# A change to a kernel

A Trainium2 kernel in raw Bass. Each change is traced through the code before it is run; then its result is given, and at the end why.

## The inputs

From the reference program:

~~~python
D_MODEL = 2048
BATCH = 1
SEQ = 256
DEPTH = 2
CHUNK = 64
Q_BLOCK = 128
NORM_EPS = 1e-6
A_HEADS = 8
A_HEAD_DIM = 128
IDX_HEADS = 16
IDX_DIM = 64
TOPK_MAX = 256
POOL_WINDOWS = (2, 4, 8, 16)
POOL_GROUP = 256
POOL_WIDTH = POOL_GROUP * len(POOL_WINDOWS)
C_HEADS = 8
Q_LORA = 512
KV_LORA = 256
QK_NOPE = 128
QK_ROPE = 64
V_HEAD = 128
ROPE_THETA = 10000.0
LRU_WIDTH = 1024
LRU_BLOCKS = 8
LRU_CONV = 4
LRU_C = 8.0
D_FF = 4096
FFN_CONV = 3
A_WIDTH = A_HEADS * A_HEAD_DIM
AB_IN = 3 * A_WIDTH + IDX_HEADS * IDX_DIM + IDX_DIM + IDX_HEADS + POOL_WIDTH
AB_OUT = A_WIDTH + POOL_WIDTH
CD_IN = Q_LORA + KV_LORA + QK_ROPE + 2 * LRU_WIDTH
CD_OUT = C_HEADS * V_HEAD + LRU_WIDTH
N_EVEN = (DEPTH + 1) // 2
N_ODD = DEPTH // 2
D_MIX = D_MODEL
N_GROUPS = 4
GROUP_W = D_MIX // N_GROUPS
HEAD_DIM = 128
N_HEADS = GROUP_W // HEAD_DIM
DIFF_QK_DIM = HEAD_DIM // 2
MOBA_BLOCK = 256
MOBA_TOPK = 3
MOBA_Q_CHUNK = 64
GLA_DK = HEAD_DIM // 2
GLA_DV = HEAD_DIM
GLA_RANK = 16
def setup_inputs(seed=0):
    out = dict(first_inputs(seed))
    for name, value in second_inputs(seed + 1).items():
        if name != "x":
            out[name + "_2"] = value
    return out
def setup_inputs(seed=0):
    import zlib
    import numpy as np
    out = dict(_drawn_inputs(seed))
    spreads = {}
    factors = {'q_norm_g': 4.454,
     'kv_norm_g': 3.309,
     'lru_ba': 5.176,
     'norm_g_2': 4.965,
     'fox_fb_2': 64.0,
     'diff_lam_2': 8.0,
     'diff_norm_g_2': 8.0,
     'gla_ba_2': 7.293,
     'gla_norm_g_2': 8.0,
     'final_norm_g_2': 7.681}
    for name, (base, spread) in spreads.items():
        noise = np.random.default_rng([zlib.crc32(name.encode()), seed]).standard_normal(out[name].shape)
        drawn = base * np.exp(spread * noise) if base else spread * noise
        out[name] = jnp.asarray(drawn.astype(out[name].dtype))
    for name, factor in factors.items():
        out[name] = (out[name] * factor).astype(out[name].dtype)
    return out
~~~

## The kernel

This version passes the check below. Parts that the changes do not touch are left out, as marked.

~~~python
import concourse.bass as bass
from concourse import mybir
from contextlib import ExitStack
import numpy as np
P = 128
T = 256
KT = 16
D_MODEL = KT * P
UB = 8
RAW = 4
SPLIT = 4
BANKS = 4
# ... lines 13 to 17 left out
VEC = [("mix_pre", 32), ("mix_post", 32), ("ffn_pre", 32), ("ffn_post", 32), ("norm2", 32), ("final", 16),
# ... lines 19 to 21 left out
TAB = [("ident", 128), ("ones", 256), ("chunk", 256), ("causal", 256), ("diff_cos", 256), ("diff_sin", 256),
# ... lines 23 to 25 left out
    at, out = 0, {}
# ... lines 27 to 31 left out
VO, TO = offsets(VEC), offsets(TAB)
AB_QI, AB_MISC, AB_Q, AB_K, AB_U, AB_V = 0, 8, 9, 17, 25, 33
AB_POOL, AB_SEL, AB_ACC, AB_KI = 42, 58, 60, 62
CD_CQ, CD_CKV, CD_KR, CD_XL, CD_YG = 0, 4, 6, 7, 15
# ... lines 36 to 46 stand in the diff
        self.norm_in = norm_in
        self.run = run
        self.meet = meet
        self.index_scores = index_scores
        self.top_k = top_k
        self.attend = attend
        self.pool = pool
# ... lines 54 to 63 stand in the diff
def program(nc, xT, pos, w, vec, tab, out, n_units):
# ... lines 65 to 67 left out
    with ctx:
# ... lines 69 to 72 left out
        BIG = sb("BIG", [P, 64, T])
        X = sb("X", [P, KT, T])
        HHI, HLO = sb("HHI", [P, KT, T], f32r), sb("HLO", [P, KT, T], f32r)
        M = sb("M", [P, KT, T])
        RING = [sb(f"RING{s}", [P, UB * P]) for s in range(RAW)]
        WHI = [sb(f"WHI{s}", [P, UB, P], f32r) for s in range(SPLIT)]
        WLO = [sb(f"WLO{s}", [P, UB, P], f32r) for s in range(SPLIT)]
        V = sb("V", [P, VO["all"]])
        TB = sb("TB", [P, TO["all"]])
        TM = sb("TM", [P, 12, T])
        SMALL = sb("SMALL", [P, 64])
        POS = sb("POS", [P, T], i32)
        BANK = [ctx.enter_context(nc.psum_tensor(f"BANK{b}", [P, 512], f32)) for b in range(8)]
        sems = {}
        def sem(name):
            if name not in sems:
                sems[name] = ctx.enter_context(nc.semaphore(name))
            return sems[name]
        def vcol(name, c):
            return V[:, bass.ds(c + VO[name], 1)]
        def tcol(name, n, at=0):
            return TB[:, TO[name] + at:TO[name] + at + n]
        ident, ones = tcol("ident", P), tcol("ones", P)
        def step_no(counts, name, n=1):
            counts[name] = counts.get(name, 0) + n
            return counts[name]
        class Run:
            def __init__(self, n, blocks, form, src, kind, dst=0, last=False):
                self.n, self.blocks, self.form, self.src = n, blocks, form, src
                self.kind, self.dst, self.last = kind, dst, last
                self.units = n * blocks // UB
        FFN = {l: [Run(64, KT, "f", "H", "ffn", l), Run(16, FF_T, "f", "HID", "m")] for l in (0, 1)}
# ... lines 105 to 111 stand in the diff
            e.load_tables()
# ... lines 113 to 148 left out
            for l in (0, 1):
                if l:
                    e.square_sum_x()
                e.rstd(D_MODEL)
# ... lines 153 to 176 stand in the diff
            e.square_sum_x()
            e.rstd(D_MODEL)
            e.finish()
# ... lines 180 to 212 left out
        NEG_MAX, SUMS, RECIPS, NEG_LAM, LAM_E, TOP8, LRU_C, FOX_F, SM = 0, 4, 8, 12, 14, 16, 24, 32, 40
        def small(at, n=1):
            return SMALL[:, at:at + n]
# ... lines 216 to 224 left out
        KN_RUN = Short(8, 2, "f", lambda m, k: BIGR[:, CD_NHI + 4 + k, :], lambda m, k: BIGR[:, CD_NLO + 4 + k, :])
# ... lines 226 to 234 stand in the diff
        QQ = M[:, 6:8, :]
        KK = M[:, 8:12, :].rearrange("p (r i) t -> p r i t", r=2)
        ST = BIG[:, GLA_ST:GLA_ST + 8, :].rearrange("p (h s) t -> p h s t", h=4)
# ... lines 238 to 241 left out
        def meet(eng, me, c):
            n = step_no(c, "meet")
            eng.drain().then_inc(sem(f"{me}_met"), 1)
# ... lines 245 to 251 stand in the diff
            if full > 1:
                with eng.Fori(1, full) as i:
                    for j in range(BANKS):
# ... lines 255 to 260 stand in the diff
            return at
# ... lines 262 to 265 left out
        def _(sp):
# ... lines 267 to 282 left out
        def _(pe):
            c = {}
            mm = nc.tensor.matmul
            def product(form, bank, s, kk, hi, lo, start, stop):
                if form == "f":
                    parts = [(WHI, hi), (WHI, lo), (WLO, hi)]
# ... lines 289 to 291 left out
                for t in (0, 1):
                    for n, (wt, x) in enumerate([(WHI, hi), (WLO, hi), (WHI, lo)]):
# ... lines 294 to 300 stand in the diff
                      (lambda k: (BIGR[:, k, :], BIGR[:, FF_T + k, :]))
                if r.src == "HID":
                    pe.wait_ge(sem("hid_lo"), step_no(c, "hid", FF_T))
                def step(i, j):
                    o = i * BANKS + (o0 + j)
                    if not isinstance(i, int) or o >= BANKS:
                        pe.wait_ge(sem("bank_free"), o - (BANKS - 1))
                    for h in range(upo):
                        at = u0 + j * upo + h
                        pe.wait_ge(sem("lo_done"), i * (BANKS * upo) + (at + 1))
                        for kk in range(UB):
                            k = h * UB + kk
                            if c.get("normed") is not None and isinstance(i, int) and i == 0 and j == 0:
                                pe.wait_ge(sem("normed_lo"), c["normed"] + k + 1)
# ... lines 315 to 321 stand in the diff
                for m in range(r.n):
                    pe.wait_ge(sem("bank_free"), o0 + m - (BANKS - 1))
# ... lines 324 to 336 left out
            def post_norm(name, l):
# ... lines 338 to 343 left out
            def index_scores():
# ... lines 345 to 352 left out
            def top_k():
                pe.wait_ge(sem("selected"), 2)
            def attend(kind, l=0):
# ... lines 356 to 361 left out
                for n in range(N + 2):
                    if n < N:
# ... lines 364 to 366 left out
                        for j in range(a.sets):
                            parts = a.operands(h, t, j)
# ... lines 369 to 381 left out
                    if 0 <= n - 2 < N and a.items[n - 2][1] == 1:
                        h, _ = a.items[n - 2]
# ... lines 384 to 389 left out
            def lru():
                pe.wait_ge(sem("conv_split"), 8)
                short(LRU_RUN)
            def rope(tiles):
                for n, (k, rot, _, _) in enumerate(tiles):
                    g = step_no(c, "rope") - 1
# ... lines 396 to 401 stand in the diff
                square_sum(2)
                pe.wait_ge(sem("normed_lo"), step_no(c, "norm_tiles", 6))
                short(Q_RUN)
# ... lines 405 to 440 stand in the diff
                        ti, par = h // 2, h % 2
# ... lines 442 to 453 left out
                                          start=True, stop=True)
# ... lines 455 to 478 stand in the diff
            A = nc.scalar.activation
# ... lines 480 to 487 left out
            def load_tables():
                act.dma_start(X[:, :, :], xT).then_inc(sem("tables"), 16)
                act.dma_start(V[:, :], vec).then_inc(sem("tables"), 16)
                act.dma_start(TB[:, :], tab).then_inc(sem("tables"), 16)
                act.dma_start(POS[:, :], pos).then_inc(sem("tables"), 16)
# ... lines 493 to 499 stand in the diff
                if r.kind == "m":
# ... lines 501 to 505 left out
                def step(i, j):
# ... lines 507 to 512 left out
                        A(BIG[:, i * BANKS + (r.dst + j), :], bank[:, 0:T], ACT.Copy).then_inc(sem("bank_free"), 1)
                    elif r.kind == "v":
                        A(tokens(r.dst, r.n)[:, :, bass.ds(i * (BANKS * P) + j * P, P)],
                          bank[:, 0:T].rearrange("p (s c) -> p s c", s=2), ACT.Copy).then_inc(sem("bank_free"), 1)
                    elif r.kind == "m":
                        if least(i) * BANKS + g0 + j >= 4:
                            act.wait_ge(sem("sq_added"), i * BANKS + (g0 + j - 3))
                        A(TM[:, j, :], bank[:, 0:T], ACT.Square).then_inc(sem("sq_done"), 1)
                        A(M[:, i * BANKS + j, :], bank[:, 0:T], ACT.Copy).then_inc(sem("bank_free"), 1)
                    high(u0 + SPLIT + j * upo + upo - 1, i, per)
                    if r.kind == "ffn" and j % 2:
                        pair = i * 2 + (p0 + j // 2)
                        act.wait_ge(sem("bank_free"), i * BANKS + (o0 + j + 1))
# ... lines 526 to 532 stand in the diff
                    act.wait_ge(sem("short_out"), step_no(c, "short_out"))
                    leave(m, BANK[(o0 + m) % BANKS])
                    if r.ends_unit(m):
                        high(u0 + SPLIT + ((m + 1) * r.blocks // UB - 1), 0, 0)
            def square_sum(n, x, new=None):
                for k in range(n):
                    if new:
                        act.wait_ge(sem(new), step_no(c, new))
# ... lines 541 to 554 left out
            def post_norm(name, l):
# ... lines 556 to 558 left out
            def index_scores():
# ... lines 560 to 566 left out
            def attend(kind, l=0):
# ... lines 568 to 571 left out
                for n in range(N + 3):
# ... lines 573 to 589 left out
                    if 0 <= n - 2 < N and a.items[n - 2][1] == 1 and kind != "diff":
                        h, _ = a.items[n - 2]
# ... lines 592 to 598 left out
            def lru():
# ... lines 600 to 609 left out
                        .then_inc(sem("bank_free"), 1)
# ... lines 611 to 619 left out
            def mla():
# ... lines 621 to 626 left out
                copy_to = lambda at: lambda m, bank: A(big(at + m), bank[:, 0:T], ACT.Copy).then_inc(sem("bank_free"), 1)
                short(Q_RUN, copy_to(CD_QN))
                short(KN_RUN, copy_to(CD_KN))
                short(KV_RUN, lambda m, bank: A(tokens(CD_V, 8)[:, :, m * P:(m + 1) * P],
                                                bank[:, 0:T].rearrange("p (s c) -> p s c", s=2), ACT.Copy)
                      .then_inc(sem("bank_free"), 1))
# ... lines 633 to 676 stand in the diff
            v = nc.vector
            TT, TS, STT = v.tensor_tensor, v.tensor_scalar, v.scalar_tensor_tensor
            def then(ins):
                ins.then_inc(sem("dve_step"), 1)
                dve.wait_ge(sem("dve_step"), step_no(c, "dve_step"))
            def low(at, i, per):
# ... lines 683 to 685 left out
                TT(WLO[at % SPLIT][:, :, :], RING[at % RAW][:, :].rearrange("p (k n) -> p k n", k=UB),
                   WHI[at % SPLIT][:, :, :].bitcast(f32), ALU.subtract).then_inc(sem("lo_done"), 1)
            def load_tables():
# ... lines 689 to 695 stand in the diff
                if r.kind == "ffn":
                    p0 = c.get("pairs", 0)
                    c["pairs"] = p0 + r.n // 2
                    f0 = 2 * p0
                def step(i, j):
                    bank = BANK[(o0 + j) % BANKS]
                    for h in range(upo - 1):
                        low(u0 + SPLIT + j * upo + h, i, per)
                    if r.kind in ("add", "ffn"):
                        dve.wait_ge(sem("unit_used"), i * per + (u0 + (j + 1) * upo))
                    if r.kind == "add":
                        x = X[:, i * BANKS + j, :]
                        TT(x, x, bank[:, 0:T], ALU.add).then_inc(sem("bank_free"), 1)
                    if r.kind == "ffn":
                        if j % 2 == 0 and least(i) * 2 + p0 + j // 2 >= 2:
                            dve.wait_ge(sem("gated"), i * 2 + (p0 + j // 2 - 1))
                        z, wc = TM[:, j, :], lambda k: vcol("ffn_w", i * BANKS + (192 * r.dst + 64 * k + j))
                        TS(z, bank[:, 0:T], wc(2), vcol("ffn_b", i * BANKS + (64 * r.dst + j)), ALU.mult, ALU.add)\
                            .then_inc(sem("conv"), 1)
                        dve.wait_ge(sem("conv"), i * (2 * BANKS) + (2 * (f0 + j) + 1))
                        STT(z[:, 1:T], bank[:, 0:T - 1], wc(1), z[:, 1:T], ALU.mult, ALU.add).then_inc(sem("conv"), 1)
                        dve.wait_ge(sem("conv"), i * (2 * BANKS) + (2 * (f0 + j) + 2))
# ... lines 718 to 724 stand in the diff
                    if leave:
# ... lines 726 to 753 left out
            def post_norm(name, l):
# ... lines 755 to 760 left out
            def index_scores():
# ... lines 762 to 848 left out
                        .then_inc(sem("bank_free"), 1)
                short(POOL_RUN, leave)
            def lru():
# ... lines 852 to 877 left out
                dve.wait_ge(sem("bank_free"), c["output"])
# ... lines 879 to 895 left out
                TT(M[:, 0:8, :], M[:, 0:8, :], BIG[:, CD_YG:CD_YG + 8, :], ALU.mult).then_inc(sem("lru_out"), 1)
                dve.wait_ge(sem("lru_hi"), 1)
                TT(HLO[:, 8:16, :], M[:, 0:8, :], HHI[:, 8:16, :].bitcast(f32), ALU.subtract)
            def rope(tiles):
                for n, (k, rot, cos, sin) in enumerate(tiles):
                    g = step_no(c, "rope")
                    dve.wait_ge(sem("rope_done"), g)
# ... lines 903 to 908 stand in the diff
                rstd(512)
# ... lines 910 to 921 left out
                for k, (r, turn) in enumerate(((TM[:, 6, :], 0.0), (TM[:, 7, :], 0.25))):
# ... lines 923 to 929 left out
                    then(TS(r, r, 2 * np.pi * turn, None, ALU.add))
                    last = TS(r, r, 3.1415925, -3.1415925, ALU.min, ALU.max)
# ... lines 932 to 979 stand in the diff
                for half in (0, 1):
                    last = TS(M[:, 4 + 2 * half:6 + 2 * half, :].rearrange("p a b -> p (a b)"), BANK[5 + half][:, :],
                              1.0 / P, EPS, ALU.mult, ALU.add)
                last.then_inc(sem("head_mean"), 1)
                dve.wait_ge(sem("head_root"), n)
# ... lines 985 to 995 stand in the diff
                masks = tcol("gla_mask", 192).rearrange("p (l t) -> p l t", l=6)
                n0 = 9 * l
                for n, B in enumerate(LEVELS):
                    if B:
# ... lines 1000 to 1003 left out
                        TT(e[:, 1], ref, even, ALU.subtract).then_inc(sem("decays"), 1)
# ... lines 1005 to 1012 left out
                    else:
                        v.tensor_copy(QQ, q)
                        for par in (0, 1):
# ... lines 1016 to 1021 stand in the diff
                    elif B == 64:
                        sc = BANK[5][0:64, :].rearrange("p (h m t) -> p h m t", h=4, m=2)
# ... lines 1024 to 1026 left out
                    elif B == 32:
                        sc = BANK[6][:, 0:256].rearrange("p (h m t) -> p h m t", h=4, m=2)
                        for m in range(4):
                            r = 64 * (m % 2)
                            last = v.tensor_copy(ST[r:r + 32, :, m // 2, 64 * m + 32:64 * m + 64], sc[r:r + 32, :, m // 2, :])
# ... lines 1032 to 1038 stand in the diff
                            then(TT(DIAG, DIAG, DIAG_NEW, ALU.add))
                d = DIAG.rearrange("p (h s t) -> p h s t", h=4, s=2)
                for j in range(8):
# ... lines 1042 to 1050 stand in the diff
                        .then_inc(sem("final"), 1)
# ... lines 1052 to 1059 stand in the diff
            c = {}
            g = nc.gpsimd
# ... lines 1062 to 1068 stand in the diff
                    def step(i, j):
                        pool.wait_ge(sem("sq_done"), i * BANKS + (g0 + j + 1))
                        if isinstance(i, int) and i == 0 and j == 0:
                            g.tensor_copy(TM[:, 4, :], TM[:, 0, :]).then_inc(sem("sq_added"), 1)
                        else:
                            pool.wait_ge(sem("sq_added"), i * BANKS + (g0 + j))
                            g.tensor_tensor(TM[:, 4, :], TM[:, 4, :], TM[:, j, :], ALU.add).then_inc(sem("sq_added"), 1)
                    groups(pool, r, step)
                if r.kind == "ffn":
                    p0 = c.get("pairs", 0)
                    c["pairs"] = p0 + r.n // 2
                    def step(i, j):
                        if j % 2 == 0:
                            return
                        k = j // 2
                        done = i * 2 + (p0 + k + 1)
                        pool.wait_ge(sem("gelu_done"), done)
                        a = TM[:, 6 + k, :]
                        g.tensor_tensor(a, TM[:, 4 + k, :], TM[:, j, :], ALU.mult).then_inc(sem("gated"), 1)
                        pool.wait_ge(sem("gated"), done)
                        g.tensor_copy(BIGR[:, i * 2 + k, :], a).then_inc(sem("hid_hi"), 1)
                        pool.wait_ge(sem("hid_hi"), done)
                        g.tensor_tensor(BIGR[:, i * 2 + (FF_T + k), :], a, BIGR[:, i * 2 + k, :].bitcast(f32), ALU.subtract)\
                            .then_inc(sem("hid_lo"), 1)
                    groups(pool, r, step)
            def index_scores():
# ... lines 1095 to 1114 left out
            def attend(kind, l=0):
                if kind == "diff":
                    k = BIG[:, Z_DK:Z_DK + 4, :]
                    g.memset(M[64:128, 8:12, :], 0.0)
                    g.memset(M[0:64, 12:16, :], 0.0)
# ... lines 1120 to 1125 stand in the diff
            nothing = lambda *a, **k: None
            schedule(Engine(
# ... lines 1128 to 1134 stand in the diff
def stream(a):
    K, N = a.shape
    b = a.reshape(K // P, P, N // P, P).transpose(2, 0, 1, 3).reshape(-1, UB, P, P)
    return b.transpose(0, 2, 1, 3).reshape(-1, P, UB * P)
def turn(half, dim):
    r = np.zeros((P, P), np.float32)
    for at in range(0, P, dim):
# ... lines 1142 to 1145 left out
def rope_tables(dim, rot, theta):
# ... lines 1147 to 1149 left out
    for at in range(0, P, dim):
        for half in (0, 1):
            rows = slice(at + half * rot // 2, at + (half + 1) * rot // 2)
            cos[rows], sin[rows] = np.cos(ang).T, np.sin(ang).T
    return cos, sin
def tables():
# ... lines 1156 to 1171 left out
    rows = np.zeros((P, 4, P), np.float32)
# ... lines 1173 to 1175 left out
    return np.concatenate([np.asarray(t[n], np.float32) for n, _ in TAB], 1)
def parameters(i):
    def rows(a, at=0):
# ... lines 1179 to 1194 left out
    return np.concatenate([v[n] for n, _ in VEC], 1)
def weights(i):
    parts = []
    pad = lambda a, n: np.concatenate([a, np.zeros((a.shape[0], n - a.shape[1]), a.dtype)], 1)
# ... lines 1199 to 1212 left out
    parts += [stream(up[:, :, :P].reshape(256, 1024)), stream(up[:, :, P:].reshape(256, 1024))]
    parts += [stream(i["cd_w_out"][0])] + ffn(1)
# ... lines 1215 to 1222 stand in the diff
    from concourse.bass_utils import run_bass_kernel_spmd
    i = {name: np.asarray(a) for name, a in inputs.items()}
# ... lines 1225 to 1235 left out
~~~

## The check

Each version is built for the chip and then run in the instruction-level simulator with its race detector on. The run must end, and the outputs must be finite and agree with the reference within bounds. A version can fail by a data race, a semaphore race, a deadlock, NaN or inf, wrong values, a read of memory that it has not written, or a refusal by the build. The simulator fills memory that was never written with NaN and refuses most reads of bytes that still belong to an earlier tile. The race detector takes semaphore waits and drains, with what follows from them, as order. Queue order serves between TensorE's matmuls and transposes, except in the row-tile case below; on another engine it does not order a compute instruction's write after an earlier compute instruction's read, whatever the distance. It also counts as data races, when nothing orders them, two engines on one PSUM bank and 32-partition quadrant, reads included; two matmuls from different row tiles of one tiling mode into one bank and quadrant; and two Pool instructions in which different Q7 cores both read or both write the same 16 partitions, the cores being counted from each operand's start partition. A wait on an engine's compute instruction covers its earlier compute instructions. Most reads of SBUF or PSUM bytes last written under another tensor's name are refused, padding included.

## Change 1, to the kernel above

~~~diff
--- before.py
+++ after.py
@@ -36,11 +36,11 @@
 CD_XHI, CD_XLO, CD_GR, CD_GI = 24, 32, 40, 48
 CD_NHI, CD_NLO, CD_QN, CD_QR, CD_KN, CD_V = 7, 13, 20, 28, 32, 40
 CD_KRZ, CD_COS, CD_SIN = 48, 50, 51
-Z_MISC, Z_FQ, Z_FK, Z_DQ, Z_DK, Z_MQ, Z_MK, Z_GQ, Z_GK, Z_G, Z_V = 0, 1, 5, 9, 13, 17, 21, 25, 27, 29, 45
+Z_FQ, Z_FK, Z_DQ, Z_DK, Z_MQ, Z_MK, Z_MISC, Z_GQ, Z_GK, Z_G, Z_V = 0, 4, 8, 12, 16, 20, 24, 25, 27, 29, 45
 class Engine:
     def __init__(self, load_tables, square_sum_x, rstd, norm_in, run, meet,
-                 index_scores, top_k, attend, pool, post_norm, lru, mla, gates,
-                 rotate, log_gates, lam, head_norm, gla, finish):
+                 index_scores, top_k, attend, pool, post_norm, lru, mla,
+                 rotate, log_gates, take_gla, head_norm, gla, finish):
         self.load_tables = load_tables
         self.square_sum_x = square_sum_x
         self.rstd = rstd
@@ -54,10 +54,9 @@
         self.post_norm = post_norm
         self.lru = lru
         self.mla = mla
-        self.gates = gates
         self.rotate = rotate
         self.log_gates = log_gates
-        self.lam = lam
+        self.take_gla = take_gla
         self.head_norm = head_norm
         self.gla = gla
         self.finish = finish
@@ -105,7 +104,8 @@
         RUNS_AB = [Run(33, KT, "f", "H", "f", AB_QI), Run(9, KT, "v", "H", "v", AB_V)]
         RUN_MIX = Run(16, KT, "f", "H", "m")
         RUN_CD = Run(23, KT, "f", "H", "f", CD_CQ)
-        RUNS_2 = [Run(45, KT, "f", "H", "f", Z_MISC), Run(16, KT, "v", "H", "v", Z_V)]
+        RUNS_2 = [Run(21, KT, "f", "H", "f", Z_MISC), Run(16, KT, "v", "H", "v", Z_V)]
+        RUN_FOX_DIFF, RUN_MOBA = Run(16, KT, "f", "H", "f", Z_FQ), Run(8, KT, "f", "H", "f", Z_MQ)
         RUN_ADD = Run(16, KT, "f", "H", "add")
         RUN_END = Run(16, KT, "f", "H", "add", last=True)
         def schedule(e):
@@ -153,24 +153,19 @@
                 e.norm_in("norm2", l)
                 for r in RUNS_2:
                     e.run(r)
+                e.run(RUN_FOX_DIFF, e.gla, l)
+                e.run(RUN_MOBA, e.log_gates, l)
                 e.meet()
-                e.gates()
                 e.rotate(l)
-                e.log_gates(l)
+                e.take_gla()
                 e.meet()
                 e.attend("fox", l)
                 e.meet()
                 e.attend("moba", l)
                 e.meet()
-                e.lam(l)
-                e.meet()
                 e.attend("diff", l)
                 e.meet()
                 e.head_norm("diff", l)
-                e.meet()
-                e.gla(l)
-                e.meet()
-                e.head_norm("gla", l)
                 e.meet()
                 e.run(RUN_END if l else RUN_ADD)
                 e.meet()
@@ -226,9 +221,10 @@
         KV_RUN = Short(8, 2, "v", KN_RUN.hi, KN_RUN.lo)
         MLA_ROPE = [(CD_QR + k, "mla_rot", big(CD_COS), big(CD_SIN)) for k in range(4)] + \
                    [(CD_KR, "mla_rot", big(CD_COS), big(CD_SIN))]
-        ROPE_2 = [(at + h, f"{kind}_rot", tcol(f"{kind}_cos", T), tcol(f"{kind}_sin", T))
-                  for kind, at in (("diff", Z_DQ), ("diff", Z_DK), ("moba", Z_MQ), ("moba", Z_MK)) for h in range(4)]
-        GLA_CUM, GLA_ST = 61, Z_DQ
+        ROPE_DIFF, ROPE_MOBA = [[(at + h, f"{kind}_rot", tcol(f"{kind}_cos", T), tcol(f"{kind}_sin", T))
+                                 for at in tiles for h in range(4)]
+                                for kind, tiles in (("diff", (Z_DQ, Z_DK)), ("moba", (Z_MQ, Z_MK)))]
+        GLA_CUM, GLA_ST = 61, Z_MQ
         LEVELS = [128, 64, 32, 16, 8, 4, 2, 1, 0]
         CUM = BIG[:, GLA_CUM:GLA_CUM + 2, :]
         EXPS = M[:, 4:6, :].rearrange("p a b -> p (a b)")
@@ -245,7 +241,14 @@
             for other in ENGINES:
                 if other != me:
                     eng.wait_ge(sem(f"{other}_met"), n)
-        def groups(eng, r, step):
+        def groups(eng, r, step, beside=None):
+            if beside:
+                for m in range(r.n):
+                    step(m // BANKS, m % BANKS)
+                    next(beside, None)
+                for _ in beside:
+                    pass
+                return
             full = r.n // BANKS - (1 if r.last else 0)
             for j in range(BANKS):
                 step(0, j)
@@ -255,6 +258,9 @@
                         step(i, j)
             for m in range(full * BANKS, r.n):
                 step(m // BANKS, m % BANKS)
+        def whole(parts):
+            for _ in parts:
+                pass
         def begin(c, units, outputs):
             at = c.get("unit", 0), c.get("output", 0)
             c["unit"], c["output"] = at[0] + units, at[1] + outputs
@@ -294,7 +300,7 @@
                         last = mm(bank[:, t * P:(t + 1) * P], x[:, t * P:(t + 1) * P], wt[s][:, kk, :],
                                   start=start and n == 0 and t == 0, stop=stop and n == 2, skip_group_check=True)
                 return last
-            def run(r):
+            def run(r, beside=None, l=0):
                 u0, o0 = begin(c, r.units, r.n)
                 upo = r.blocks // UB
                 src = (lambda k: (HHI[:, k, :], HLO[:, k, :])) if r.src == "H" else \
@@ -315,7 +321,7 @@
                             last = product(r.form, BANK[(o0 + j) % BANKS], at % SPLIT, kk, *src(k),
                                            k == 0, k == r.blocks - 1)
                         last.then_inc(sem("unit_used"), 1)
-                groups(pe, r, step)
+                groups(pe, r, step, beside and beside(l, o0))
                 c["normed"] = None
             def short(r):
                 u0, o0 = begin(c, r.n * r.blocks // UB, r.n)
@@ -396,6 +402,7 @@
                     if n >= 2:
                         pe.wait_ge(sem("rope_read"), g - 1)
                     mm(BANK[4 + n % 2][:, 0:T], tcol(rot, P), big(k), start=True, stop=True).then_inc(sem("rope_done"), 1)
+                    yield
                 pe.wait_ge(sem("rope_read"), c["rope"])
             def mla():
                 square_sum(4)
@@ -405,36 +412,53 @@
                 short(KN_RUN)
                 short(KV_RUN)
                 pe.wait_ge(sem("bank_free"), c["output"])
-                rope(MLA_ROPE)
-            def log_gates(l):
+                whole(rope(MLA_ROPE))
+            def decay_logits(l):
                 mm(BANK[5][:, 0:T], V[0:16, VO["gla_wa2"] + 256 * l:VO["gla_wa2"] + 256 * l + P],
                    BIG[0:16, Z_MISC, :], start=True, stop=True)
                 mm(BANK[5][:, T:2 * T], V[0:16, VO["gla_wa2"] + 256 * l + P:VO["gla_wa2"] + 256 * l + 2 * P],
                    BIG[0:16, Z_MISC, :], start=True, stop=True).then_inc(sem("decay_logit"), 1)
+            def log_gates(l, o0):
+                pe.wait_ge(sem("bank_free"), o0)
+                pe.wait_ge(sem("head_mean"), c["head_norm"])
+                turn = rope(ROPE_DIFF)
+                next(turn)
+                yield
+                next(turn)
                 pe.wait_ge(sem("forget_sum"), l + 1)
                 for t in (0, 1):
-                    last = mm(BANK[6][:, 4 * t:4 * t + 4], TM[32:36, 3, t * P:(t + 1) * P], ident[32:36, 32:36],
+                    last = mm(BANK[6][:, 4 * t:4 * t + 4], TM[32:36, 1, t * P:(t + 1) * P], ident[32:36, 32:36],
                               start=True, stop=True)
                 last.then_inc(sem("forget_cols"), 1)
+                yield
                 for h in range(4):
+                    next(turn)
+                    if h == 1:
+                        pe.wait_ge(sem("forget_taken"), l + 1)
                     if h >= 2:
                         pe.wait_ge(sem("fox_bias"), 4 * l + h - 1)
-                    mm(BANK[h % 2][:, 0:T], TB[32:36, TO["head_row"] + h * P:TO["head_row"] + (h + 1) * P],
-                       TM[32:36, 3, :], start=True, stop=True).then_inc(sem("forget_rows"), 1)
+                    mm(BANK[7 - h % 2][:, 0:T], TB[32:36, TO["head_row"] + h * P:TO["head_row"] + (h + 1) * P],
+                       TM[32:36, 1, :], start=True, stop=True).then_inc(sem("forget_rows"), 1)
+                    yield
+                next(turn)
+                pe.wait_ge(sem("fox_bias"), 4 * l + 4)
+                pe.wait_ge(sem("lam_products"), l + 1)
+                mm(BANK[6][:, 0:2], ones[0:64, :], SMALL[0:64, LAM_E:LAM_E + 2], start=True, stop=True)\
+                    .then_inc(sem("lam_summed"), 1)
+                yield
+                whole(turn)
             def head_norm(kind, l):
                 n = step_no(c, "head_norm")
-                if kind == "diff":
-                    pass
                 pe.wait_ge(sem("head_squared"), n)
                 for half in (0, 1):
                     last = mm(BANK[5 + half][:, :], ones, M[:, 4 + 2 * half:6 + 2 * half, :].rearrange("p a b -> p (a b)"),
                               start=True, stop=True)
                 last.then_inc(sem("head_summed"), 1)
-            def lam(l):
-                pe.wait_ge(sem("lam_products"), l + 1)
-                mm(BANK[6][:, 0:2], ones[0:64, :], SMALL[0:64, LAM_E:LAM_E + 2], start=True, stop=True)\
-                    .then_inc(sem("lam_summed"), 1)
-            def gla(l):
+            def gla(l, o0):
+                pe.wait_ge(sem("bank_free"), o0)
+                decay_logits(l)
+                yield
+                yield
                 for n, B in enumerate(LEVELS):
                     pe.wait_ge(sem("level_ready"), step_no(c, "level"))
                     for h in range(4):
@@ -455,24 +479,27 @@
                         else:
                             for j in range(8):
                                 r = 32 * (j % 4)
-                                last = mm(BANK[7 if n % 2 else 3][r:r + 32, (2 * h + j // 4) * 32:(2 * h + j // 4 + 1) * 32],
+                                last = mm(BANK[7][r:r + 32, (2 * h + j // 4) * 32:(2 * h + j // 4 + 1) * 32],
                                           KK[:, par, ti, 32 * j:32 * j + 32], QQ[:, ti, 32 * j:32 * j + 32],
                                           start=True, stop=True)
                     last.then_inc(sem("level_scored"), 1)
+                    yield
                 pe.wait_ge(sem("gla_scores"), l + 1)
                 for h in range(4):
                     vals = tokens(Z_V, 16)
-                    mm(BANK[h % 2][:, (h // 2) * T:(h // 2 + 1) * T], vals[:, 0, (12 + h) * P:(13 + h) * P],
+                    mm(BANK[4 + h % 2][:, (h // 2) * T:(h // 2 + 1) * T], vals[:, 0, (12 + h) * P:(13 + h) * P],
                        ST[:, h, 0, :], start=True, stop=False)
-                    mm(BANK[h % 2][:, (h // 2) * T + P:(h // 2 + 1) * T], vals[:, 1, (12 + h) * P:(13 + h) * P],
+                    mm(BANK[4 + h % 2][:, (h // 2) * T + P:(h // 2 + 1) * T], vals[:, 1, (12 + h) * P:(13 + h) * P],
                        ST[:, h, 1, P:T], start=False, stop=True).then_inc(sem("gla_out"), 1)
+                yield
+                head_norm("gla", l)
             nothing = lambda *a, **k: None
             schedule(Engine(
                 load_tables=lambda: pe.wait_ge(sem("tables"), 64), square_sum_x=lambda first=False: square_sum(KT),
                 rstd=nothing, norm_in=norm_in, run=run, meet=lambda: meet(pe, "pe", c), index_scores=index_scores,
                 top_k=top_k, attend=attend, pool=lambda: (pe.wait_ge(sem("pooled"), 1), short(POOL_RUN)),
-                post_norm=post_norm, lru=lru, mla=mla, gates=nothing, rotate=lambda l: rope(ROPE_2),
-                log_gates=log_gates, lam=lam, head_norm=head_norm, gla=gla, finish=nothing))
+                post_norm=post_norm, lru=lru, mla=mla, rotate=lambda l: whole(rope(ROPE_MOBA)),
+                log_gates=log_gates, take_gla=nothing, head_norm=head_norm, gla=gla, finish=nothing))
         @block.scalar
         def _(act):
             c = {}
@@ -493,7 +520,7 @@
                 for u in range(SPLIT):
                     high(u, 0, 0)
                 act.wait_ge(sem("tables"), 64)
-            def run(r):
+            def run(r, beside=None, l=0):
                 u0, o0 = begin(c, r.units, r.n)
                 upo = r.blocks // UB
                 per = BANKS * upo
@@ -526,7 +553,7 @@
                         if least(i) * 2 + p0 + j // 2 >= 2:
                             act.wait_ge(sem("gated"), pair - 1)
                         A(TM[:, 4 + j // 2, :], TM[:, j - 1, :], ACT.Gelu_apprx_tanh).then_inc(sem("gelu_done"), 1)
-                groups(act, r, step)
+                groups(act, r, step, beside and beside(l, o0))
             def short(r, leave):
                 u0, o0 = begin(c, r.n * r.blocks // UB, r.n)
                 for m in range(r.n):
@@ -633,44 +660,55 @@
                 act.wait_ge(sem("angles"), 1)
                 A(big(CD_SIN), TM[:, 6, :], ACT.Sin).then_inc(sem("sines"), 1)
                 A(big(CD_COS), TM[:, 7, :], ACT.Sin).then_inc(sem("sines"), 1)
-            def log_gates(l):
-                act.wait_ge(sem("gate_abs"), 2 * l + 1)
-                A(TM[32:36, 1, :], TM[32:36, 1, :], ACT.Exp, scale=-1.0).then_inc(sem("gate_exp"), 1)
-                act.wait_ge(sem("gate_exp"), 4 * l + 1)
-                A(TM[32:36, 1, :], TM[32:36, 1, :], ACT.Ln, bias=1.0).then_inc(sem("gate_exp"), 1)
-                act.wait_ge(sem("gate_abs"), 2 * l + 2)
-                A(TM[:, 6:8, :], TM[:, 6:8, :], ACT.Exp, scale=-1.0).then_inc(sem("gate_exp"), 1)
-                act.wait_ge(sem("gate_exp"), 4 * l + 3)
-                A(TM[:, 6:8, :], TM[:, 6:8, :], ACT.Ln, bias=1.0).then_inc(sem("gate_exp"), 1)
-            def gates():
-                n = step_no(c, "silu")
-                z = BIG[:, Z_G:Z_G + 16, :]
-                A(z, z, ACT.Silu).then_inc(sem("silu"), 1)
-            def lam(l):
+            def log_gates(l, o0):
+                act.wait_ge(sem("forget_abs"), l + 1)
+                A(TM[32:36, 1, :], TM[32:36, 1, :], ACT.Exp, scale=-1.0).then_inc(sem("forget_exp"), 1)
+                act.wait_ge(sem("forget_exp"), 2 * l + 1)
+                A(TM[32:36, 1, :], TM[32:36, 1, :], ACT.Ln, bias=1.0).then_inc(sem("forget_exp"), 1)
+                for _ in range(6):
+                    yield
                 act.wait_ge(sem("lam_summed"), l + 1)
                 A(small(LAM_E, 2), BANK[6][:, 0:2], ACT.Exp).then_inc(sem("lam_exp"), 1)
             def head_norm(kind, l):
                 n = step_no(c, "head_norm")
                 A(M[:, 4:8, :], M[:, 0:4, :], ACT.Square).then_inc(sem("head_squared"), 1)
+                if kind == "gla":
+                    yield
                 act.wait_ge(sem("head_mean"), n)
                 A(M[:, 4:8, :], M[:, 4:8, :], ACT.Sqrt).then_inc(sem("head_root"), 1)
-                act.wait_ge(sem("head_gated"), n)
-                at = 4 if kind == "diff" else 12
-                A(HHI[:, at:at + 4, :], M[:, 0:4, :], ACT.Copy).then_inc(sem("heads_hi"), 1)
-            def gla(l):
+                if kind == "diff":
+                    act.wait_ge(sem("head_gated"), n)
+                    A(HHI[:, 4:8, :], M[:, 0:4, :], ACT.Copy).then_inc(sem("heads_hi"), 1)
+            def gla(l, o0):
                 q = BIG[:, Z_GQ:Z_GQ + 2, :]
+                act.wait_ge(sem("bank_free"), o0)
                 A(q, q, ACT.Copy, scale=64 ** -0.5).then_inc(sem("gla_scaled"), 1)
+                act.wait_ge(sem("decay_abs"), l + 1)
+                A(TM[:, 6:8, :], TM[:, 6:8, :], ACT.Exp, scale=-1.0).then_inc(sem("decay_exp"), 1)
+                act.wait_ge(sem("decay_exp"), 2 * l + 1)
+                A(TM[:, 6:8, :], TM[:, 6:8, :], ACT.Ln, bias=1.0).then_inc(sem("decay_exp"), 1)
+                yield
                 for n, B in enumerate(LEVELS[:-1]):
                     act.wait_ge(sem("decays"), step_no(c, "decays"))
                     A(EXPS, EXPS, ACT.Exp).then_inc(sem("decays_exp"), 1)
+                    yield
+                for gate in range(4):
+                    z = BIG[:, Z_G + 4 * gate:Z_G + 4 * gate + 4, :]
+                    A(z, z, ACT.Silu).then_inc(sem("silu"), 1)
+                    if gate % 2:
+                        yield
+                act.wait_ge(sem("gla_taken"), l + 1)
+                yield from head_norm("gla", l)
+            def take_gla():
+                A(HHI[:, 12:16, :], BIG[:, Z_G + 12:Z_G + 16, :], ACT.Copy).then_inc(sem("gla_hi"), 1)
             def finish():
                 rstd(D_MODEL)
             schedule(Engine(
                 load_tables=load_tables, square_sum_x=lambda first=False: square_sum(KT, lambda k: X[:, k, :]),
                 rstd=rstd, norm_in=lambda name, l: normed([HHI[:, k, :] for k in range(KT)]), run=run,
                 meet=lambda: meet(act, "act", c), index_scores=index_scores, top_k=lambda: None, attend=attend,
-                pool=pool, post_norm=post_norm, lru=lru, mla=mla, gates=gates, rotate=lambda l: None,
-                log_gates=log_gates, lam=lam, head_norm=head_norm, gla=gla, finish=lambda: None))
+                pool=pool, post_norm=post_norm, lru=lru, mla=mla, rotate=lambda l: None,
+                log_gates=log_gates, take_gla=take_gla, head_norm=lambda kind, l: whole(head_norm(kind, l)), gla=gla, finish=lambda: None))
         @block.vector
         def _(dve):
             c = {}
@@ -689,7 +727,7 @@
                 for u in range(SPLIT):
                     low(u, 0, 0)
                 dve.wait_ge(sem("tables"), 64)
-            def run(r):
+            def run(r, beside=None, l=0):
                 u0, o0 = begin(c, r.units, r.n)
                 upo = r.blocks // UB
                 per = BANKS * upo
@@ -718,7 +756,7 @@
                         STT(z[:, 2:T], bank[:, 0:T - 2], wc(0), z[:, 2:T], ALU.mult, ALU.add)\
                             .then_inc(sem("bank_free"), 1)
                     low(u0 + SPLIT + j * upo + upo - 1, i, per)
-                groups(dve, r, step)
+                groups(dve, r, step, beside and beside(l, o0))
             def short(r, leave=None):
                 u0, o0 = begin(c, r.n * r.blocks // UB, r.n)
                 for m in range(r.n):
@@ -903,6 +941,7 @@
                     TT(TM[:, 2 + n % 2, :], BANK[4 + n % 2][:, 0:T], sin, ALU.mult).then_inc(sem("rope_read"), 1)
                     then(TT(big(k), big(k), cos, ALU.mult))
                     last = TT(big(k), big(k), TM[:, 2 + n % 2, :], ALU.add)
+                    yield
                 then(last)
             def mla():
                 squares(4)
@@ -932,48 +971,64 @@
                 last.then_inc(sem("angles"), 1)
                 dve.wait_ge(sem("sines"), 2)
                 dve.wait_ge(sem("bank_free"), c["output"])
-                rope(MLA_ROPE)
+                whole(rope(MLA_ROPE))
                 v.memset(BIG[64:128, CD_KRZ, :], 0.0)
                 v.memset(BIG[0:64, CD_KRZ + 1, :], 0.0)
                 v.tensor_copy(BIG[0:64, CD_KRZ, :], BIG[0:64, CD_KR, :])
                 v.tensor_copy(BIG[64:128, CD_KRZ + 1, :], BIG[64:128, CD_KR, :]).then_inc(sem("rope_keys"), 1)
                 dve.wait_ge(sem("rope_keys"), 1)
-            def log_gates(l):
-                rows = slice(32, 36)
-                x, e = TM[rows, 0, :], TM[rows, 1, :]
-                then(TS(x, BIG[rows, Z_MISC, :], V[rows, VO["fox_fb"] + l:VO["fox_fb"] + l + 1], None, ALU.add))
-                STT(e, x, -1.0, x, ALU.mult, ALU.max).then_inc(sem("gate_abs"), 1)
+            def decay_sums(l):
                 dve.wait_ge(sem("decay_logit"), l + 1)
                 for i in (0, 1):
                     last = TS(TM[:, 4 + i, :], BANK[5][:, i * T:(i + 1) * T], vcol("gla_ba", 2 * l + i), None, ALU.add)
                 then(last)
-                STT(TM[:, 6:8, :], TM[:, 4:6, :], -1.0, TM[:, 4:6, :], ALU.mult, ALU.max).then_inc(sem("gate_abs"), 1)
-                dve.wait_ge(sem("gate_exp"), 4 * l + 2)
-                then(STT(x, x, 0.0, e, ALU.min, ALU.subtract))
-                v.tensor_tensor_scan(TM[rows, 3, :], TB[rows, TO["ones"]:TO["ones"] + T], x, 0.0, ALU.mult, ALU.add)\
-                    .then_inc(sem("forget_sum"), 1)
-                dve.wait_ge(sem("gate_exp"), 4 * l + 4)
+                STT(TM[:, 6:8, :], TM[:, 4:6, :], -1.0, TM[:, 4:6, :], ALU.mult, ALU.max).then_inc(sem("decay_abs"), 1)
+                dve.wait_ge(sem("decay_exp"), 2 * l + 2)
                 then(STT(TM[:, 4:6, :], TM[:, 4:6, :], 0.0, TM[:, 6:8, :], ALU.min, ALU.subtract))
                 then(TS(TM[:, 4:6, :], TM[:, 4:6, :], 1.0 / 16, None, ALU.mult))
                 for i in (0, 1):
-                    v.tensor_tensor_scan(CUM[:, i, :], tcol("ones", T), TM[:, 4 + i, :], 0.0, ALU.mult, ALU.add)
+                    last = v.tensor_tensor_scan(CUM[:, i, :], tcol("ones", T), TM[:, 4 + i, :], 0.0, ALU.mult, ALU.add)
+                then(last)
+            def log_gates(l, o0):
+                rows = slice(32, 36)
+                x, e = TM[rows, 0, :], TM[rows, 1, :]
+                dve.wait_ge(sem("bank_free"), o0)
+                turn = rope(ROPE_DIFF)
+                then(TS(x, BIG[rows, Z_MISC, :], V[rows, VO["fox_fb"] + l:VO["fox_fb"] + l + 1], None, ALU.add))
+                STT(e, x, -1.0, x, ALU.mult, ALU.max).then_inc(sem("forget_abs"), 1)
+                next(turn)
+                dve.wait_ge(sem("forget_exp"), 2 * l + 2)
+                then(STT(x, x, 0.0, e, ALU.min, ALU.subtract))
+                v.tensor_tensor_scan(e, TB[rows, TO["ones"]:TO["ones"] + T], x, 0.0, ALU.mult, ALU.add)\
+                    .then_inc(sem("forget_sum"), 1)
+                yield
+                next(turn)
                 dve.wait_ge(sem("forget_cols"), l + 1)
-                then(v.tensor_copy(small(FOX_F, 8), BANK[6][:, 0:8]))
+                v.tensor_copy(small(FOX_F, 8), BANK[6][:, 0:8]).then_inc(sem("forget_taken"), 1)
+                dve.wait_ge(sem("forget_taken"), l + 1)
+                lf = V[0:64, VO["diff_lam"] + 4 * l:VO["diff_lam"] + 4 * l + 4].rearrange("p (a b) -> p a b", b=2)
+                TT(SMALL[0:64, LAM_E:LAM_E + 2], lf[:, :, 0], lf[:, :, 1], ALU.mult).then_inc(sem("lam_products"), 1)
+                yield
                 for h in range(4):
+                    next(turn)
                     dve.wait_ge(sem("forget_rows"), 4 * l + h + 1)
                     for t in (0, 1):
                         W = P * (t + 1)
-                        last = STT(M[:, 2 * h + t, 0:W], BANK[h % 2][:, 0:W], small(FOX_F + 4 * t + h),
+                        last = STT(M[:, 2 * h + t, 0:W], BANK[7 - h % 2][:, 0:W], small(FOX_F + 4 * t + h),
                                    table_mask("causal")(h, t), ALU.subtract, ALU.subtract, reverse1=True)
                     last.then_inc(sem("fox_bias"), 1)
-                dve.wait_ge(sem("fox_bias"), 4 * l + 4)
-            LAM0 = [0.8 - 0.6 * float(np.exp(-0.3 * l)) for l in (0, 1)]
-            def lam(l):
-                lf = V[0:64, VO["diff_lam"] + 4 * l:VO["diff_lam"] + 4 * l + 4].rearrange("p (a b) -> p a b", b=2)
-                TT(SMALL[0:64, LAM_E:LAM_E + 2], lf[:, :, 0], lf[:, :, 1], ALU.mult).then_inc(sem("lam_products"), 1)
+                    yield
+                next(turn)
                 dve.wait_ge(sem("lam_exp"), l + 1)
                 then(TT(small(NEG_LAM), small(LAM_E + 1), small(LAM_E), ALU.subtract))
                 then(TS(small(NEG_LAM), small(NEG_LAM), -LAM0[l], None, ALU.add))
+                yield
+                whole(turn)
+            LAM0 = [0.8 - 0.6 * float(np.exp(-0.3 * l)) for l in (0, 1)]
+            def take_gla():
+                n = step_no(c, "gla_hi")
+                dve.wait_ge(sem("gla_hi"), n)
+                TT(HLO[:, 12:16, :], BIG[:, Z_G + 12:Z_G + 16, :], HHI[:, 12:16, :].bitcast(f32), ALU.subtract)
             def head_norm(kind, l):
                 n = step_no(c, "head_norm")
                 dve.wait_ge(sem("head_summed"), n)
@@ -985,11 +1040,18 @@
                 then(v.reciprocal(M[:, 4:8, :], M[:, 4:8, :]))
                 then(STT(M[:, 0:4, :], M[:, 0:4, :], vcol(f"{kind}_norm", l), M[:, 4:8, :], ALU.mult, ALU.mult))
                 at = 4 if kind == "diff" else 12
-                STT(M[:, 0:4, :], M[:, 0:4, :], 1.0 - LAM0[l] if kind == "diff" else 1.0, BIG[:, Z_G + at:Z_G + at + 4, :],
-                    ALU.mult, ALU.mult).then_inc(sem("head_gated"), 1)
-                dve.wait_ge(sem("heads_hi"), n)
-                TT(HLO[:, at:at + 4, :], M[:, 0:4, :], HHI[:, at:at + 4, :].bitcast(f32), ALU.subtract)
-            def gla(l):
+                gate = BIG[:, Z_G + at:Z_G + at + 4, :]
+                if kind == "gla":
+                    dve.wait_ge(sem("silu"), 4 * (l + 1))
+                    TT(gate, M[:, 0:4, :], gate, ALU.mult)
+                    return
+                STT(M[:, 0:4, :], M[:, 0:4, :], 1.0 - LAM0[l], gate, ALU.mult, ALU.mult).then_inc(sem("head_gated"), 1)
+                dve.wait_ge(sem("heads_hi"), l + 1)
+                TT(HLO[:, 4:8, :], M[:, 0:4, :], HHI[:, 4:8, :].bitcast(f32), ALU.subtract)
+            def gla(l, o0):
+                dve.wait_ge(sem("bank_free"), o0)
+                decay_sums(l)
+                yield
                 q, k = BIG[:, Z_GQ:Z_GQ + 2, :], BIG[:, Z_GK:Z_GK + 2, :]
                 dve.wait_ge(sem("gla_scaled"), l + 1)
                 dve.wait_ge(sem("gla_zeroed"), l + 1)
@@ -1016,6 +1078,7 @@
                             half = slice(64 * par, 64 * par + 64)
                             last = v.tensor_copy(KK[half, par], k[half])
                     last.then_inc(sem("level_ready"), 1)
+                    yield
                     dve.wait_ge(sem("level_scored"), n0 + n + 1)
                     if B == 128:
                         then(v.tensor_copy(ST[:, :, 0, P:T], BANK[4][:, :].rearrange("p (h t) -> p h t", h=4)))
@@ -1032,7 +1095,7 @@
                         then(last)
                     else:
                         mask = masks[:, n - 3:n - 2, :].broadcast_to([P, 8, 32])
-                        sc = BANK[7 if n % 2 else 3][:, 0:256].rearrange("p (a t) -> p a t", a=8)
+                        sc = BANK[7][:, 0:256].rearrange("p (a t) -> p a t", a=8)
                         to = DIAG if n == 3 else DIAG_NEW
                         then(TT(to.rearrange("p (a t) -> p a t", a=8), sc, mask, ALU.mult))
                         if n > 3:
@@ -1042,9 +1105,13 @@
                     r, s = 32 * (j % 4), j // 4
                     last = v.tensor_copy(ST[r:r + 32, :, s, 32 * j:32 * j + 32], d[r:r + 32, :, s, :])
                 last.then_inc(sem("gla_scores"), 1)
+                yield
+                dve.wait_ge(sem("gla_out"), 4 * l + 4)
                 for h in range(4):
-                    dve.wait_ge(sem("gla_out"), 4 * l + 4)
-                    v.tensor_copy(M[:, h, :], BANK[h % 2][:, (h // 2) * T:(h // 2 + 1) * T])
+                    last = v.tensor_copy(M[:, h, :], BANK[4 + h % 2][:, (h // 2) * T:(h // 2 + 1) * T])
+                last.then_inc(sem("gla_taken"), 1)
+                yield
+                head_norm("gla", l)
             def finish():
                 for k in range(KT):
                     STT(M[:, k, :], X[:, k, :], vcol("final", k), TM[:, 10, :], ALU.mult, ALU.mult)\
@@ -1052,8 +1119,8 @@
             schedule(Engine(
                 load_tables=load_tables, square_sum_x=lambda first=False: squares(KT), rstd=rstd, norm_in=norm_in,
                 run=run, meet=lambda: meet(dve, "dve", c), index_scores=index_scores, top_k=top_k, attend=attend,
-                pool=pool, post_norm=post_norm, lru=lru, mla=mla, gates=lambda: None,
-                rotate=lambda l: rope(ROPE_2), log_gates=log_gates, lam=lam, head_norm=head_norm, gla=gla,
+                pool=pool, post_norm=post_norm, lru=lru, mla=mla,
+                rotate=lambda l: whole(rope(ROPE_MOBA)), log_gates=log_gates, take_gla=take_gla, head_norm=head_norm, gla=gla,
                 finish=finish))
         @block.gpsimd
         def _(pool):
@@ -1062,7 +1129,9 @@
             def then(ins):
                 ins.then_inc(sem("pool_step"), 1)
                 pool.wait_ge(sem("pool_step"), step_no(c, "pool_step"))
-            def run(r):
+            def run(r, beside=None, l=0):
+                if beside:
+                    beside(l)
                 if r.kind == "m":
                     g0 = c.get("m_outputs", 0)
                     c["m_outputs"] = g0 + r.n
@@ -1120,6 +1189,7 @@
                     g.tensor_copy(M[0:64, 8:12, :], k[0:64])
                     g.tensor_copy(M[64:128, 12:16, :], k[64:128]).then_inc(sem("keys_halved"), 1)
             def gla(l):
+                pool.wait_ge(sem("decay_logit"), l + 1)
                 g.memset(ST, 0.0)
                 g.memset(QQ, 0.0)
                 g.memset(KK, 0.0).then_inc(sem("gla_zeroed"), 1)
@@ -1128,7 +1198,7 @@
                 load_tables=lambda: pool.wait_ge(sem("tables"), 64), square_sum_x=nothing, rstd=nothing,
                 norm_in=nothing, run=run, meet=lambda: meet(pool, "pool", c), index_scores=index_scores,
                 top_k=nothing, attend=attend, pool=nothing, post_norm=nothing, lru=nothing, mla=nothing,
-                gates=nothing, rotate=nothing, log_gates=nothing, lam=nothing, head_norm=nothing, gla=gla,
+                rotate=nothing, log_gates=nothing, take_gla=nothing, head_norm=nothing, gla=gla,
                 finish=nothing))
 def columns(a):
     return np.ascontiguousarray(a.reshape(-1, P).T)
@@ -1215,8 +1285,8 @@
     for l in (0, 1):
         (fq, fk, fv, ff, fg, dq, dk, dv, dg, mq, mk, mv, mg, gq, gk, gv, ga, gg) = np.split(
             i["w_in_2"][l], np.cumsum([512, 512, 512, 4] + [512] * 9 + [256, 256, 512, 16]), 1)
-        parts += [stream(a) for a in (pad(np.concatenate([ga, ga, ff], 1), P), fq, fk, dq, dk, mq, mk, gq, gk,
-                                      fg, dg, mg, gg, fv, dv, mv, gv, i["w_out_2"][l])]
+        parts += [stream(a) for a in (pad(np.concatenate([ga, ga, ff], 1), P), gq, gk, fg, dg, mg, gg, fv, dv, mv, gv,
+                                      fq, fk, dq, dk, mq, mk, i["w_out_2"][l])]
     return np.concatenate(parts)
 def kernel(**inputs):
     import concourse.bacc as bacc
~~~

### Trace

1. The hunks, in order.
- Z_ constants: BIG tiles become FQ 0, FK 4, DQ 8, DK 12, MQ 16, MK 20, MISC 24, GQ 25, GK 27, G 29, V 45.
- Engine and schedule: `gates` and `lam` go, `take_gla` comes. RUN_FOX_DIFF (16 outputs) carries `gla` and RUN_MOBA (8) carries `log_gates`. The separate gla and head_norm("gla") phases, with their meets, go.
- `ROPE_2` is split, and GLA_ST moves to BIG 16–23.
- `groups` gains `beside`; `whole` is added; `rope` becomes a generator.
- PE: decay logits split off; gla output to BANK 4/5, low levels to BANK 7 only, fox rows to BANK 7/6.
- ACT: new sems forget_exp, decay_exp, four silu increments; `head_norm` becomes a generator; `take_gla` writes HHI 12–15.
- DVE: decay_sums, log_gates, take_gla; head_norm branches by kind.
- Pool: `beside(l)`, and a wait on decay_logit.
- Weights: reordered stream.

2. Do tiles match the stream? The first run fills 24–44: misc, gq 25–26, gk 27–28, then fg, dg, mg, gg from 29. The 16 v outputs go to tiles 45–60, and CUM is 61–62. Then fq, fk, dq, dk fill 0–15 and mq, mk fill 16–23. The `parts` order is the same.

3. Can the ST memset hit live HID data? FFN used BIGR. Pool now has `pool.wait_ge(sem("decay_logit"), l + 1)`; PE reaches that increment after its HID matmuls and after `bank_free` reaches o0. That orders BIG 16–23. M was last read by DVE before the norm that PE waited for, so QQ and KK are ordered too.

4. Does gla interleave without a cycle? After output m PE, ACT and DVE each take one `next`.
- m=0: PE issues decay logits, DVE takes sums, ACT does exp and ln.
- m=1: DVE sets level 0, ACT exponentiates, PE is idle.
- m=2: PE scores level 0; DVE waits level_scored 1, then sets level 1 with ACT's second exp.
- m=9: DVE sets level 8 (no exp); ACT runs two silus.
- m=10: PE scores level 8; DVE takes it and raises gla_scores.
- m=11: PE does outputs, DVE raises gla_taken, ACT squares.
- m=12: PE sums, DVE head_mean, ACT sqrt, DVE finishes.
PE's main product at m needs units split at m−2, so each wait looks to the same or an earlier slot. No cycle here.

5. Is BANK 7 reused too early now that BANK 3 is dropped? DVE's `then(TT(to..., sc, mask...))` completes before the next level_ready, and PE waits for that. BANK 4/5 outputs follow gla_scores. PE's head sums into BANK 5/6 wait head_squared, which ACT raises after gla_taken, covering DVE's BANK 5 reads. The main products stay in banks 0–3. No conflict.

6. In-place and M hazards. ACT waits `bank_free` at o0 before rewriting q and the gates. DVE writes M 0–3 after gla_out, which follows gla_scores and thus the DIAG reads. The final `TT(gate, M[:, 0:4, :], gate, ALU.mult)` reads M with no increment, but log_gates runs `then(...)` before fox bias rewrites M, and a wait covers earlier instructions.

7. log_gates over 8 outputs.
- m=0: rope 0, forget abs, exp, ln, scan.
- m=1: rope 1, columns into BANK 6, forget_taken, lam_products.
- m=2..5: rope 2..5 and rows h=0..3 in banks 7, 6, 7, 6; h=1 waits forget_taken, h=2 and 3 wait fox_bias 4l+1 and 4l+2.
- m=6: PE does rope 6, then lam after fox_bias 4l+4; ACT, after six further yields, reads BANK 6; DVE takes lam_exp.
- m=7: rope 7 and the final rope_read.
PE's BANK 5 rope write at m=1 follows `pe.wait_ge(sem("head_mean"), c["head_norm"])`, so DVE has left it. `e` moved to TM row 1, away from rope's rows 2 and 3. The block is ordered and does not cycle.

8. take_gla runs after a meet, so HHI and HLO 12–15 are no longer moving operands of the runs. ACT raises gla_hi once a layer and DVE counts the same. Closed.

9. Do the head_norm counters still agree? On each engine `n = step_no(c, "head_norm")` counts both kinds. Layer 0: gla takes n=1, the later diff takes n=2. PE's head_summed, DVE's head_mean and ACT's head_squared and head_root rise for both kinds, so they reach 2.

head_gated is different. DVE's gla branch is `dve.wait_ge(sem("silu"), 4 * (l + 1))`, `TT(gate, M[:, 0:4, :], gate, ALU.mult)`, `return`: no increment. Only the diff path has `.then_inc(sem("head_gated"), 1)`, so in layer 0 it ends at 1.

ACT's diff path is `act.wait_ge(sem("head_gated"), n)` with n=2. Could ACT's counter be 1 there? No: gla reaches it through `yield from head_norm("gla", l)`, which runs the same `step_no` on the same c at m=11, before diff. The old code incremented head_gated for both kinds, so n matched then.

10. What follows? ACT sits at head_gated ≥ 2 with the value 1. DVE, having raised it once, sits at `dve.wait_ge(sem("heads_hi"), l + 1)`, needing 1; ACT increments heads_hi only behind its own wait. DVE's wait was converted to l + 1, ACT's was not. The next head_gated increment lies in layer 1, behind this block on DVE. PE and Pool then stop at the next meet, for act_met and dve_met. Some omitted lines cannot be inspected, but the printed lines show no other head_gated increment.

11. Weighing. Layouts, bank reuse and interleaving held in everything printed. The head_gated count is off by one on every schedule, in layer 0's diff head norm, with no dependence on timing. No race or unwritten read was found ahead of it. The forecast is a hang: ACT waits for head_gated 2 while DVE waits for heads_hi 1.

Verdict before the run: it deadlocks (chance of passing: 3 in 100).

### Result

The version deadlocked.

~~~text
DeadlockException: Deadlock detected!
simulate(): machine quiescent with 7 timeline(s) still parked — deadlock:
  Core 0: DVE waits for ACT, ACT waits for DVE.
  The program has branches, so an instruction said to be still to come may never run.
  Core 0: DVE is stuck at I-20799 (TensorTensor, kernel.py:1050): heads_hi (Sem192) is 0 and must be >= 1. ACT I-16797 (Activation, kernel.py:681) would add 1, but ACT is stuck at it; 1 more instruction would add to it.
  Core 0: ACT is stuck at I-16797 (Activation, kernel.py:681): head_gated (Sem191) is 1 and must be >= 2. DVE I-21760 (TensorScalarPtr, kernel.py:1048) would add 1, but comes 541 instructions after I-20799, where DVE is stuck.
  Core 0: SP is stuck at I-22405 (FusedRegOps, just before kernel.py:278): lo_done (Sem104) is 718 and must be >= 719. DVE I-20805 (TensorTensor, kernel.py:724) would add 1, but comes 4 instructions after I-20799, where DVE is stuck; 117 more instructions would add to it.
  Core 0: PE is stuck at I-9717 (EventSemaphore, just before kernel.py:296): act_met (Sem114) is 12 and must be >= 13. ACT I-16798 (Drain, just before kernel.py:513) would add 1, but comes 1 instruction after I-16797, where ACT is stuck; 8 more instructions would add to it.
  Core 0: PL is stuck at I-22345 (EventSemaphore): act_met (Sem114) is 12 and must be >= 13. ACT I-16798 (Drain, just before kernel.py:513) would add 1, but comes 1 instruction after I-16797, where ACT is stuck; 8 more instructions would add to it.
~~~

## Trying a fix

Steps 9 and 10 of the trace found this fault. `head_gated` is 1 because only the diff branch on DVE raises it, while ACT asks for n = 2; DVE holds at `heads_hi` >= 1. ACT's wait must count diff norms only, as DVE's `l + 1` does.

~~~diff
--- before.py
+++ after.py
@@ -678,5 +678,5 @@
                 A(M[:, 4:8, :], M[:, 4:8, :], ACT.Sqrt).then_inc(sem("head_root"), 1)
                 if kind == "diff":
-                    act.wait_ge(sem("head_gated"), n)
+                    act.wait_ge(sem("head_gated"), l + 1)
                     A(HHI[:, 4:8, :], M[:, 0:4, :], ACT.Copy).then_inc(sem("heads_hi"), 1)
             def gla(l, o0):
~~~

DVE raises head_gated once a layer, so ACT now waits for 1 and then 2, and its heads_hi increments match DVE's waits. head_mean and head_root still rise for both kinds and keep n. The next head_gated increment lies behind DVE's heads_hi wait, so the count cannot race. The risk is a fault after this point that the deadlock hid: the rest of layer 0, or layer 1's reuse of M, BIG and the banks, likely ordered by the meets and by decay_logit. Chance of passing: 87 in 100.

The patched version passed the check.

The run confirms the count and found no second fault behind it in either layer; the patched version was not run on a chip. The patch cures the fault: ACT still waits for DVE's gated product, and the change's overlap stays whole. It adds no order. Raising `head_gated` in DVE's gla branch would also satisfy n, with an increment that has no other use. The forecast's "likely" rests on left-out lines.

## Why change 1 failed

The rule comes from the code: a wait's target must not exceed the increments that can be issued without passing that wait. The old kernel raised `head_gated` for both kinds, which protected n. A chip would hang too: the Trainium skill's page on debugging hangs names unsatisfiable semaphore waits as a cause. That is not run.

The trace in hindsight. Step 9 decided it by counting the calls against the increments, and step 10 predicted both stuck waits with their values; these two steps hold.

One detail of step 7 is false: `e` did not move, being `TM[rows, 1, :]` in both versions. What moved is the output of the `tensor_tensor_scan`, from TM row 3 into `e`; the step's conclusion, that it now lies away from rope's rows 2 and 3, stands. Recounting step 4's slots, level 0 scored at m=2, level 8 at m=10 and the head sums at m=12, agrees with the printed yields.

Step 3's word on M and parts of step 4's exponent handshake rest on left-out lines. The patched version, which differs in one line, settles for this checker the doubts closed in steps 3 to 8; step 8's `gla_hi` count also closes from the printed code.

To carry over. When a change drops a semaphore increment from one of two paths that share a call counter, recount every wait on that semaphore whose target comes from that counter, on every engine and in the new call order.
